# A change to a kernel

A Trainium2 kernel in Tile. Each change is traced through the code before it is run; then its result is given, and at the end why.

## The inputs

From the reference program:

~~~python
D_MODEL = 1024
BATCH = 1
SEQ = 512
DEPTH = 2
GRID_W = 64
CTX_LEN = 256
MIX_W = D_MODEL
FN_W = MIX_W // 4
FN_GROUPS = 4
FN_GD = FN_W // FN_GROUPS
NA_HD = 64
NA_W = 3 * MIX_W // 8
NA_HEADS = NA_W // NA_HD
NA_KH = 8
NA_KW = 16
GLA_HEADS = 4
GLA_V_W = MIX_W - FN_W - NA_W
GLA_DV = GLA_V_W // GLA_HEADS
GLA_QK_W = GLA_V_W // 2
GLA_DK = GLA_QK_W // GLA_HEADS
GLA_RANK = 16
GLA_GATE_NORM = 16.0
GLA_CHUNK = 64
ROPE_BASE = 10000.0
D_FF = ((8 * D_MODEL // 3 + 255) // 256) * 256
N_IN = FN_W + 3 * NA_W + 2 * GLA_QK_W + 2 * GLA_V_W + 2 * GLA_RANK
EPS = 1e-6
kernel_name = "hybrid_fnet_natten_gla_prefix_block"
F32 = jnp.float32
_drawn_inputs = setup_inputs
def setup_inputs(seed: int = 0) -> dict:
    key = jax.random.key(seed)
    ks = jax.random.split(key, 20)
    nrm = lambda k, shape, s: jax.random.normal(k, shape, F32) * s
    return {
        "x": nrm(ks[0], (BATCH, SEQ, D_MODEL), 1.0),
        "c": nrm(ks[1], (BATCH, D_MODEL), 1.0),
        "ctx": nrm(ks[2], (BATCH, CTX_LEN, D_MODEL), 1.0),
        "c_ctx": nrm(ks[3], (D_MODEL,), 1.0),
        "ada_w": nrm(ks[4], (DEPTH, D_MODEL, 6 * D_MODEL), 0.5 * D_MODEL ** -0.5),
        "ada_b": nrm(ks[5], (DEPTH, 6 * D_MODEL), 0.01),
        "norm_mix": 1.0 + nrm(ks[6], (DEPTH, D_MODEL), 0.02),
        "norm_ffn": 1.0 + nrm(ks[7], (DEPTH, D_MODEL), 0.02),
        "w_in": nrm(ks[8], (DEPTH, D_MODEL, N_IN), D_MODEL ** -0.5),
        "fnet_w": nrm(ks[9], (DEPTH, FN_W, FN_W), FN_W ** -0.5),
        "na_q_norm": 1.0 + nrm(ks[10], (DEPTH, NA_HD), 0.02),
        "na_k_norm": 1.0 + nrm(ks[11], (DEPTH, NA_HD), 0.02),
        "na_rpb": nrm(ks[12], (DEPTH, NA_HEADS, 2 * NA_KH - 1, 2 * NA_KW - 1), 0.1),
        "gla_alpha_w": nrm(ks[13], (DEPTH, 2, GLA_RANK, GLA_QK_W), GLA_RANK ** -0.5),
        "gla_alpha_b": nrm(ks[14], (DEPTH, 2, GLA_QK_W), 0.1),
        "gla_o_norm": 1.0 + nrm(ks[15], (DEPTH, GLA_DV), 0.02),
        "w_out": nrm(ks[16], (DEPTH, MIX_W, D_MODEL), MIX_W ** -0.5),
        "ffn_w1": nrm(ks[17], (DEPTH, D_MODEL, D_FF), D_MODEL ** -0.5),
        "ffn_w3": nrm(ks[18], (DEPTH, D_MODEL, D_FF), D_MODEL ** -0.5),
        "ffn_w2": nrm(ks[19], (DEPTH, D_FF, D_MODEL), D_FF ** -0.5),
    }
def setup_inputs(seed=0):
    import zlib
    import numpy as np
    out = dict(_drawn_inputs(seed))
    spreads = {}
    factors = {'ada_b': 3.68,
     'norm_mix': 7.434,
     'norm_ffn': 6.552,
     'na_q_norm': 8.0,
     'na_k_norm': 8.0,
     'na_rpb': 8.0,
     'gla_alpha_b': 7.155,
     'gla_o_norm': 8.0}
    for name, (base, spread) in spreads.items():
        noise = np.random.default_rng([zlib.crc32(name.encode()), seed]).standard_normal(out[name].shape)
        drawn = base * np.exp(spread * noise) if base else spread * noise
        out[name] = __import__('jax').numpy.asarray(drawn.astype(out[name].dtype))
    for name, factor in factors.items():
        out[name] = (out[name] * factor).astype(out[name].dtype)
    return out
~~~

## The kernel

This version passes the check below.

~~~python
from contextlib import ExitStack
import numpy as np
import concourse.bacc as bacc
import concourse.bass as bass
import concourse.tile as tile
from concourse import mybir
from concourse.bass_utils import run_bass_kernel_spmd
F32 = mybir.dt.float32
F32R = mybir.dt.float32r
U32 = mybir.dt.uint32
AF = mybir.ActivationFunctionType
ALU = mybir.AluOpType
AX = mybir.AxisListType.X
PSUM = bass.MemoryType.PSUM
DM = 1024
KD = 8
TL, TC = 512, 256
DEPTH = 2
NFF = 22
EPS = 1e-6
NEG = -1e30
FF_PARTS = ((0, 8), (8, 15), (15, 22))
def _consts():
    f = np.float32
    c = {}
    c["ident"] = np.eye(128, dtype=f)
    s = np.arange(128)[:, None]
    t = np.arange(128)[None, :]
    same = (s // 64) == (t // 64)
    c["tri"] = np.stack([same & (s <= t), same & (s > t), same & (s >= t), same & (s < t)], 1).astype(f)
    c["msk"] = np.stack([same & (t >= s), same & (t <= s)], 1).astype(f)
    c["ind"] = (np.arange(128)[:, None] // 64 == np.arange(2)[None, :]).astype(f)
    pos = np.arange(TL)
    inv = 10000.0 ** (-np.arange(12) / 12.0)
    cs = np.zeros((TL, 2, 2, 24))
    for half, p in enumerate((pos // 64, pos % 64)):
        ang = (p[:, None].astype(f) * inv.astype(f)[None, :]).astype(np.float64)
        cs[:, 0, half, :12] = np.cos(ang)
        cs[:, 0, half, 12:] = np.cos(ang)
        cs[:, 1, half, :12] = -np.sin(ang)
        cs[:, 1, half, 12:] = np.sin(ang)
    c["rope"] = cs.reshape(4, 128, 2, 48).transpose(1, 0, 2, 3).astype(f)
    i = np.arange(64)
    th = 2 * np.pi * ((i[:, None] * i[None, :]) % 64) / 64
    d64 = np.zeros((2, 128, 128))
    for b in range(2):
        sl = slice(64 * b, 64 * b + 64)
        d64[0, sl, sl] = np.cos(th) / 8.0
        d64[1, sl, sl] = -np.sin(th) / 8.0
    c["d64"] = d64.transpose(1, 0, 2).astype(f)
    for nm, L in (("dftl", TL), ("dftc", TC)):
        i = np.arange(L)
        th = 2 * np.pi * ((i[:, None] * i[None, :]) % L) / L
        m = np.stack([np.cos(th), np.sin(th)]) / np.sqrt(L)
        c[nm] = m.reshape(2, L // 256, 2, 128, L).transpose(0, 1, 3, 2, 4).astype(f)
    return c
def _rpb_index():
    out = np.full((2, 128, 256), -1, np.int64)
    for q in range(128):
        for k in range(256):
            blk, r2, ck = k // 128, (k % 128) // 16, k % 16
            r, cq = q // 16, 8 + q % 16
            kc = 16 * blk + ck
            if cq - 8 <= kc < cq + 8:
                out[0, q, k] = (r2 - r + 7) * 31 + (kc - cq + 15)
            piece, r, c8 = q // 64, (q % 64) // 8, q % 8
            if blk == piece:
                cq = c8 if piece == 0 else 56 + c8
                kc = ck if piece == 0 else 48 + ck
                dc = min(max(kc - cq, -15), 15)
                out[1, q, k] = (r2 - r + 7) * 31 + dc + 15
    return out
def _layout(inp):
    a = {k: np.asarray(v) for k, v in inp.items()}
    f = np.float32
    h = dict(_consts())
    kp = lambda w: w.reshape(KD, 128, -1).transpose(1, 0, 2)
    h["xt"] = kp(a["x"][0].T)
    h["cxt"] = kp(a["ctx"][0].T)
    h["cc"] = kp(np.stack([a["c"][0], a["c_ctx"]], 1))
    w = a["ada_w"].reshape(DEPTH, KD, 128, 3, 2048)
    h["adaw"] = w.transpose(0, 3, 1, 2, 4)
    h["adab"] = a["ada_b"].reshape(DEPTH, 48, 128).transpose(0, 2, 1)
    h["nmix"] = a["norm_mix"].reshape(DEPTH, KD, 128).transpose(0, 2, 1)
    h["nffn"] = a["norm_ffn"].reshape(DEPTH, KD, 128).transpose(0, 2, 1)
    w = a["w_in"]
    pts = np.cumsum([256, 384, 384, 384, 192, 192, 384, 384, 32])
    fx, nq, nk, nv, gq, gk, gv, gg, ga = np.split(w, pts[:-1], axis=2)
    tm = lambda z: z.reshape(DEPTH, 4, 2, 128, -1).transpose(0, 1, 3, 2, 4)
    h["wfx"] = tm(fx)
    h["wg0"] = tm(np.concatenate([gq, gk, ga], 2))
    h["wg"] = np.stack([tm(z) for z in (gv, gg, nk, nv, nq)], 1)
    h["fnw"] = a["fnet_w"].reshape(DEPTH, 2, 128, 256).transpose(0, 2, 1, 3)
    g = np.stack([a["na_q_norm"], a["na_k_norm"]], 2)
    h["nag"] = np.concatenate([g, g], 1)
    rp = np.concatenate([a["na_rpb"].reshape(DEPTH, 6, 465), np.full((DEPTH, 6, 1), NEG, f)], 2)
    h["rpb"] = rp[:, :, _rpb_index()].transpose(0, 1, 3, 2, 4)
    al = np.zeros((DEPTH, 33, 2, 192), f)
    al[:, 0:16, 0] = a["gla_alpha_w"][:, 0]
    al[:, 16:32, 1] = a["gla_alpha_w"][:, 1]
    al[:, 32] = a["gla_alpha_b"]
    h["alpha"] = al.reshape(DEPTH, 33, 384)
    h["ogain"] = np.tile(a["gla_o_norm"], (1, 4)).reshape(DEPTH, 1, 384)
    w = a["w_out"].reshape(DEPTH, KD, 128, 4, 256)
    h["woa"] = w[:, [5, 6, 7, 0, 1]].transpose(0, 3, 2, 1, 4)
    h["wob"] = w[:, 2:5].transpose(0, 3, 2, 1, 4)
    w = np.stack([a["ffn_w1"], a["ffn_w3"]], 1).reshape(DEPTH, 2, KD, 128, NFF, 128)
    h["w13"] = w.transpose(0, 4, 3, 1, 2, 5)
    w = a["ffn_w2"].reshape(DEPTH, NFF, 128, 4, 2, 128).transpose(0, 3, 2, 4, 1, 5)
    for i, (p, q) in enumerate(FF_PARTS):
        h[f"w2{i}"] = w[:, :, :, :, p:q]
    return {k: np.ascontiguousarray(v, dtype=f) for k, v in h.items()}
def hybrid_kernel(tc, d, out, dbg=None):
    nc = tc.nc
    ctx = ExitStack()
    V, S, G, T = nc.vector, nc.scalar, nc.gpsimd, nc.tensor
    def pool(stack, name, side=None, bufs=1, space=None):
        kw = {"space": space} if space is not None else {}
        if side:
            kw["side"] = side
        return stack.enter_context(tc.tile_pool(name=name, bufs=bufs, reuse_waits="tile", **kw))
    uid = [0]
    def mk(p, shape, dt=F32, tag=None, bufs=None):
        uid[0] += 1
        kw = {}
        if bufs:
            kw["bufs"] = bufs
        return p.tile(shape, dt, tag=tag or f"u{uid[0]}", name=f"{tag or 'u'}_{uid[0]}", **kw)
    def dump(name, ap):
        if dbg and name in dbg:
            nc.sync.dma_start(out=dbg[name], in_=ap)
    psp = pool(ctx, "psum", space=PSUM)
    PA = lambda: mk(psp, [128, 512], F32, "a", 3)
    PB = lambda: mk(psp, [128, 512], F32, "b", 3)
    PM = lambda: mk(psp, [128, 512], F32, "m", 2)
    turn = [0]
    def dense(kinds):
        turn[0] += 1
        return {"a": PA, "b": PB, "m": PM}[kinds[turn[0] % len(kinds)]]()
    def mm(o, l, r, start, stop):
        T.matmul(o, lhsT=l, rhs=r, start=start, stop=stop, skip_group_check=True)
    def mm3(o, lh, ll, rh, rl, start, stop):
        mm(o, lh, rh, start, False)
        mm(o, ll, rh, False, False)
        mm(o, lh, rl, False, stop)
    def tt(e, o, a, b, op):
        e.tensor_tensor(out=o, in0=a, in1=b, op=op)
    def stt(o, a, s, b, op0, op1):
        V.scalar_tensor_tensor(out=o, in0=a, scalar=s, in1=b, op0=op0, op1=op1)
    def act(o, i, f=AF.Identity, **kw):
        S.activation(out=o, in_=i, func=f, **kw)
    def split(src, h, l):
        act(h, src, AF.Copy)
        tt(V, l, src, h.bitcast(F32), ALU.subtract)
    cp = pool(ctx, "const", "left")
    def const(name, shape, dt=F32):
        t = mk(cp, shape, dt)
        nc.sync.dma_start(out=t, in_=d[name])
        return t
    c32 = mk(cp, [128, KD, 32])
    G.memset(c32, 0.0)
    cin = mk(cp, [128, KD, 2])
    nc.sync.dma_start(out=cin, in_=d["cc"])
    cth = mk(cp, [128, KD, 2])
    act(cth, cin, AF.Tanh, scale=0.5)
    cu = mk(cp, [128, KD, 2])
    stt(cu, cth, 1.0, cin, ALU.add, ALU.mult)
    V.tensor_scalar(out=c32[:, :, 0:2], in0=cu, scalar1=0.5, scalar2=None, op0=ALU.mult)
    ident = const("ident", [128, 128])
    ones = mk(cp, [128, 128])
    V.memset(ones, 1.0)
    mhalf = mk(cp, [128, 8])
    V.memset(mhalf, -0.5)
    def open_x(l, srcl, srcc):
        st_ = ExitStack()
        xp = pool(st_, f"x{l}", "left")
        xl = [mk(xp, [128, TL]) for _ in range(KD)]
        xc = [mk(xp, [128, TC]) for _ in range(KD)] if srcc is not None else None
        for k in range(KD):
            if xc:
                nc.scalar.dma_start(out=xc[k], in_=srcc[:, k])
            nc.scalar.dma_start(out=xl[k], in_=srcl[:, k])
        return st_, xl, xc
    xst, xl, xc = open_x("in", d["xt"], d["cxt"])
    modT = [mk(cp, [128, 2, 48]) for _ in range(DEPTH)]
    smod = [mk(cp, [128, 2, 2, KD]) for _ in range(DEPTH)]
    def ada(l, q, rawp, bufs, PS):
        ps = PS()
        for k in range(KD):
            w = mk(rawp, [128, 4, 512], F32, "adaw", bufs)
            nc.sync.dma_start(out=w, in_=d["adaw"][l, q, k])
            for j in range(4):
                mm(ps[32 * j:32 * j + 32, :], c32[:, k, :], w[:, j, :], k == 0, k == KD - 1)
        sb = mk(rawp, [128, 512], F32, "adas", 1)
        act(sb, ps, AF.Copy)
        tp = PS()
        for i in range(4):
            T.transpose(tp[:, 128 * i:128 * i + 128], sb[:, 128 * i:128 * i + 128], ident)
        v = tp.rearrange("p (i j s) -> p s i j", i=4, j=4)
        for s in range(2):
            tt(V, modT[l][:, s, 16 * q:16 * q + 16].rearrange("p (j i) -> p i j", i=4), v[:, s],
               adab[l][:, 16 * q:16 * q + 16].rearrange("p (j i) -> p i j", i=4), ALU.add)
            if q == 0:
                stt(smod[l][:, s, 0], modT[l][:, s, 8:16], 1.0, nmix[l], ALU.add, ALU.mult)
            if q == 2:
                stt(smod[l][:, s, 1], modT[l][:, s, 32:40], 1.0, nffn[l], ALU.add, ALU.mult)
    adab, nmix, nffn = [], [], []
    for l in range(DEPTH):
        for lst, nm, n in ((adab, "adab", 48), (nmix, "nmix", KD), (nffn, "nffn", KD)):
            t = mk(cp, [128, n])
            nc.sync.dma_start(out=t, in_=d[nm][l])
            lst.append(t)
    drp = pool(ctx, "scratch", space=bass.MemoryType.DRAM)
    def norm_mod(xs, n, sc, sh, hs, tp):
        big = lambda tag, bufs: mk(tp, [128, TL], F32, tag, bufs)[:, :n]
        acc = big("nacc", 1)
        act(acc, xs[0], AF.Square)
        for k in range(1, KD):
            sq = big("nsq", 2)
            act(sq, xs[k], AF.Square)
            tt(V, acc, acc, sq, ALU.add)
        nt = n // 128
        sp = PA()
        for t in range(nt):
            mm(sp[:, t:t + 1], acc[:, 128 * t:128 * t + 128], ones[:, 0:1], t == 0, True)
        ms = mk(tp, [128, 4], F32, "nms", 2)
        V.tensor_scalar(out=ms[:, :nt], in0=sp[:, :nt], scalar1=1.0 / DM, scalar2=EPS, op0=ALU.mult, op1=ALU.add)
        rs = mk(tp, [128, 4], F32, "nrs", 2)
        tt(G, rs[:, :nt], ms[:, :nt], mhalf[:, :nt], ALU.pow)
        dg = big("ndg", 1).rearrange("p (a b) -> p a b", b=128)
        tt(V, dg, ident[:, None, :].to_broadcast([128, nt, 128]), rs[:, :nt, None].to_broadcast([128, nt, 128]),
           ALU.mult)
        rb = PA()
        mm(rb[:, :n], ones, dg.rearrange("p a b -> p (a b)"), True, True)
        for k in range(KD):
            t_ = big("nt", 2)
            stt(t_, xs[k], sc[:, k:k + 1], rb[:, :n], ALU.mult, ALU.mult)
            act(hs[k][:, 0], t_, AF.Identity, bias=sh[:, k:k + 1])
            stt(hs[k][:, 1], t_, sh[:, k:k + 1], hs[k][:, 0].bitcast(F32), ALU.add, ALU.subtract)
    def wload(p, src, shape, rb=2, hb=2, cap=None):
        n = int(np.prod(shape))
        cap = cap or n
        r = mk(p, [128, cap], F32, "raw", rb)[:, :n]
        nc.sync.dma_start(out=r, in_=src)
        hh = mk(p, [128, cap], F32R, "wh", hb)[:, :n]
        ll = mk(p, [128, cap], F32R, "wl", hb)[:, :n]
        split(r, hh, ll)
        pat = {2: "p (a b) -> p a b", 3: "p (a b c) -> p a b c"}[len(shape)]
        kw = dict(zip("abc", shape))
        return hh.rearrange(pat, **kw), ll.rearrange(pat, **kw)
    tri = const("tri", [128, 4, 128])
    msk = const("msk", [128, 2, 128])
    ind = const("ind", [128, 2])
    rope = const("rope", [128, 4, 2, 48])
    d64 = const("d64", [128, 2, 128])
    def lconst(nm, l, shape):
        t = mk(cp, shape, F32, "l_" + nm, 1)
        src = d[nm][l]
        nc.sync.dma_start(out=t, in_=src.to_broadcast(shape) if nm == "ogain" else src)
        return t
    for l in range(DEPTH):
        last = l == DEPTH - 1
        ctx_q = not last
        tiles = [0, 1, 2, 3, 4, 5]
        qtiles = tiles if ctx_q else tiles[2:]
        scr = {n: mk(drp, [TL + TC, 384], F32, f"scr_{n}{l}") for n in "kvqg"}
        p1 = ExitStack()
        hp = pool(p1, f"h{l}", "right")
        wp = pool(p1, f"w{l}", "right")
        hl = [mk(hp, [128, 2, TL], F32R) for _ in range(KD)]
        hc = [mk(hp, [128, 2, TC], F32R) for _ in range(KD)]
        nst_ = ExitStack()
        np0 = pool(nst_, f"n{l}", "left")
        if l == 0:
            ada(0, 0, np0, 4, PA)
        norm_mod(xc, TC, smod[l][:, 1, 0], modT[l][:, 1, 0:8], hc, np0)
        norm_mod(xl, TL, smod[l][:, 0, 0], modT[l][:, 0, 0:8], hl, np0)
        nst_.close()
        xst.close()
        alpha = lconst("alpha", l, [33, 384])
        nag = lconst("nag", l, [128, 2])
        qg = mk(cp, [128, 1], F32, "qg", 1)
        stt(qg, nag[:, 0:1], 0.125, nag[:, 1:2], ALU.mult, ALU.mult)
        ogb = lconst("ogain", l, [128, 384])
        fnw = lconst("fnw", l, [128, 2, 256])
        tp = pool(p1, f"t{l}", "right")
        zst, gst, s1 = ExitStack(), ExitStack(), ExitStack()
        zp = pool(zst, f"z{l}", "left")
        gp = pool(gst, f"gla{l}", "left")
        s1p = pool(s1, f"gs{l}", "left")
        def ht(k, part, i):
            if i < 2:
                return hc[k][:, part, 128 * i:128 * i + 128]
            return hl[k][:, part, 128 * i - 256:128 * i - 128]
        def wgroup(src, cols):
            return [wload(wp, src[i], (2, cols), 2, 5, 832) for i in range(4)]
        def group(src, cols, specs, evac):
            w = wgroup(src, cols)
            for i, c0 in specs:
                ps = dense("mb")[:, :cols - c0]
                for k in range(KD):
                    wh, wl = w[k // 2]
                    mm3(ps, ht(k, 0, i), ht(k, 1, i), wh[:, k % 2, c0:], wl[:, k % 2, c0:], k == 0, k == KD - 1)
                evac(i, ps)
        gqk = {}
        gv = {i: mk(gp, [128, 384], F32, f"gv{i}") for i in tiles}
        aT = mk(gp, [33, 768])
        V.memset(aT[32:33, :], 1.0)
        def ev_qk(i, ps):
            gqk[i] = mk(gp, [128, 8, 48], F32, "gqk", 6)
            ga = mk(tp, [128, 32], F32, "ga", 2)
            if i >= 2:
                raw = mk(tp, [128, 8, 48], F32, "raw_qk", 1)
                act(raw.rearrange("p a b -> p (a b)"), ps[:, :384], AF.Copy)
                act(ga, ps[:, 384:416], AF.Copy)
                t = i - 2
                t1 = mk(tp, [128, 8, 48], F32, "rp1", 1)
                t2 = mk(tp, [128, 8, 48], F32, "rp2", 1)
                cb = rope[:, t, 0][:, None, :].to_broadcast([128, 8, 48])
                tt(G, t1, raw, cb, ALU.mult)
                r4 = raw.rearrange("p a (h u w) -> p a h u w", h=2, u=2)
                o4 = t2.rearrange("p a (h u w) -> p a h u w", h=2, u=2)
                s4 = rope[:, t, 1].rearrange("p (h u w) -> p h u w", h=2, u=2)
                for u in range(2):
                    tt(G, o4[:, :, :, u], r4[:, :, :, 1 - u],
                       s4[:, None, :, u].to_broadcast([128, 8, 2, 12]), ALU.mult)
                tt(G, gqk[i], t1, t2, ALU.add)
            else:
                c0 = 0 if ctx_q else 192
                act(gqk[i].rearrange("p a b -> p (a b)")[:, c0:], ps[:, 0:384 - c0], AF.Copy)
                act(ga, ps[:, 384 - c0:416 - c0], AF.Copy)
            tps = PA()
            T.transpose(tps[:32, 0:128], ga, ident)
            act(aT[0:32, 128 * i:128 * i + 128], tps[:32, 0:128], AF.Copy)
        both = [(i, 0) for i in tiles]
        qonly = [(i, 0) for i in qtiles]
        group(d["wg0"][l], 416, [(i, 0 if i in qtiles else 192) for i in tiles], ev_qk)
        group(d["wg"][l, 0], 384, both, lambda i, ps: act(gv[i], ps, AF.Copy))
        npad = 2
        kend = [mk(s1p, [128, 8, 64]) for _ in range(npad)]
        glp = [mk(s1p, [128, 8, 64]) for _ in range(npad)]
        qin = {i: mk(gp, [128, 8, 64]) for i in qtiles}
        kin = {i: mk(gp, [128, 8, 64]) for i in qtiles}
        for t in kend + glp + list(qin.values()) + list(kin.values()):
            G.memset(t[:, :, 48:64], 0.0)
        st = {c: mk(gp, [128, 4, 96]) for c in range(12)}
        dec = mk(gp, [128, 6, 4, 2])
        v3 = lambda a: a.rearrange("p (a b) -> p a b", b=48)
        v4 = lambda a: a.rearrange("p (s a b) -> p s a b", s=2, a=4)
        p4 = lambda a: a[:, :, 0:48].rearrange("p (s a) b -> p s a b", s=2)
        for n, i in enumerate(tiles):
            zps = PA()[:, :384]
            mm(zps, aT[:, 128 * i:128 * i + 128], alpha, True, True)
            ab = mk(s1p, [128, 384], F32, "ab", 2)
            act(ab, zps, AF.Abs)
            act(ab, ab, AF.Exp, scale=-1.0)
            act(ab, ab, AF.Ln, bias=1.0)
            gl = glp[n % npad]
            stt(gl[:, :, 0:48], v3(zps), 0.0, v3(ab), ALU.min, ALU.subtract)
            dps = PA()
            for dp in range(4):
                mm(dps[:, 2 * dp:2 * dp + 2], gl[:, 2 * dp:2 * dp + 2, :].rearrange("p a b -> p (a b)"), ind,
                   dp == 0, True)
            act(dec[:, i].rearrange("p a b -> p (a b)"), dps[:, 0:8], AF.Exp, scale=1.0 / 16)
            bs = PA()[:, :384]
            for dr in range(2):
                mm(v3(bs)[:, 4 * dr:4 * dr + 4], tri[:, 2 * dr + 1], gl[:, 4 * dr:4 * dr + 4, 0:48], dr == 0, True)
            ee = mk(s1p, [128, 384], F32, "ee", 1)
            act(ee, bs, AF.Exp, scale=1.0 / 16)
            kb = gqk[i][:, 4:8][:, None].to_broadcast([128, 2, 4, 48])
            ke = kend[n % npad]
            tt(V, p4(ke), kb, v4(ee), ALU.mult)
            if i in qtiles:
                bi = PA()[:, :384]
                for dr in range(2):
                    mm(v3(bi)[:, 4 * dr:4 * dr + 4], tri[:, 2 * dr], gl[:, 4 * dr:4 * dr + 4, 0:48], dr == 0, True)
                eb = mk(s1p, [128, 384], F32, "eb", 1)
                act(eb, bi, AF.Exp, scale=1.0 / 16)
                en = mk(s1p, [128, 384], F32, "en", 1)
                act(en, bi, AF.Exp, scale=-1.0 / 16)
                qb = gqk[i][:, 0:4][:, None].to_broadcast([128, 2, 4, 48])
                tt(V, p4(qin[i]), qb, v4(eb), ALU.mult)
                tt(V, p4(kin[i]), kb, v4(en), ALU.mult)
            for ch in range(2):
                rows = slice(64 * ch, 64 * ch + 64)
                kv = PA()[:, :384]
                for dp in range(4):
                    for hh in range(2):
                        h = 2 * (dp % 2) + hh
                        mm(kv[64 * hh:64 * hh + 64, 96 * dp:96 * dp + 96], ke[rows, 2 * dp + hh],
                           gv[i][rows, 96 * h:96 * h + 96], dp == 0, True)
                act(st[2 * i + ch].rearrange("p a b -> p (a b)"), kv, AF.Copy)
        order = [list(range(12)), [3, 2, 1, 0] + list(range(11, 3, -1))]
        for n in range(1, 12):
            for dr in range(2):
                c, pr = order[dr][n], order[dr][n - 1]
                for pa in range(2):
                    dp = 2 * dr + pa
                    stt(st[c][:, dp], st[pr][:, dp], dec[:, c // 2, dp, c % 2:c % 2 + 1], st[c][:, dp],
                        ALU.mult, ALU.add)
        prev = [{order[dr][n]: order[dr][n - 1] for n in range(1, 12)} for dr in range(2)]
        def headnorm(dst, ps):
            sq = mk(tp, [128, 384], F32, "hsq", 1)
            act(sq, ps, AF.Square)
            ss = mk(tp, [128, 6], F32, "hss", 2)
            V.tensor_reduce(out=ss, in_=sq.rearrange("p (h e) -> p h e", h=6), op=ALU.add, axis=AX)
            V.tensor_scalar(out=ss, in0=ss, scalar1=1.0 / 64, scalar2=EPS, op0=ALU.mult, op1=ALU.add)
            rs = mk(tp, [128, 6], F32, "hrs", 2)
            tt(G, rs, ss, mhalf[:, :6], ALU.pow)
            tt(V, dst.rearrange("p (h e) -> p h e", h=6), ps.rearrange("p (h e) -> p h e", h=6),
               rs[:, :, None].to_broadcast([128, 6, 64]), ALU.mult)
        def ev_scr(nm):
            def ev(i, ps):
                dst = mk(tp, [128, 384], F32, "nst", 2)
                if nm in "kq":
                    headnorm(dst, ps)
                elif nm == "v":
                    act(dst, ps, AF.Copy)
                else:
                    th = mk(tp, [128, 384], F32, "gth", 1)
                    act(th, ps, AF.Tanh, scale=0.5)
                    stt(th, th, 1.0, ps, ALU.add, ALU.mult)
                    tt(G, dst, th, ogb, ALU.mult)
                nc.sync.dma_start(out=scr[nm][128 * i:128 * i + 128], in_=dst)
            return ev
        group(d["wg"][l, 1], 384, qonly, ev_scr("g"))
        group(d["wg"][l, 2], 384, both, ev_scr("k"))
        group(d["wg"][l, 3], 384, both, ev_scr("v"))
        group(d["wg"][l, 4], 384, qonly, ev_scr("q"))
        zl = [mk(zp, [128, 2, TL], F32R) for _ in range(2)]
        zc = [mk(zp, [128, 2, TC], F32R) for _ in range(2)] if ctx_q else None
        w = wgroup(d["wfx"][l], 256)
        for m in range(2):
            sl = slice(128 * m, 128 * m + 128)
            for (hs, n, z) in ((hc, TC, zc), (hl, TL, zl)):
                if z is None:
                    continue
                ps = dense("mb")[:, :n]
                for k in range(KD):
                    wh, wl = w[k // 2]
                    mm3(ps, wh[:, k % 2, sl], wl[:, k % 2, sl], hs[k][:, 0], hs[k][:, 1], k == 0, k == KD - 1)
                split(ps, z[m][:, 0], z[m][:, 1])
        p1.close()
        s1.close()
        if l == 0:
            dump("gv2", gv[2])
        yst = ExitStack()
        yp = pool(yst, f"y{l}", "right")
        ygl = [mk(yp, [128, 2, 3, 128], F32R) for _ in range(4)]
        ygc = [mk(yp, [128, 2, 3, 128], F32R) for _ in range(2)] if ctx_q else None
        yfl = [mk(yp, [128, 2, TL], F32R) for _ in range(2)]
        yfc = [mk(yp, [128, 2, TC], F32R) for _ in range(2)] if ctx_q else None
        s2 = ExitStack()
        s2p = pool(s2, f"gt{l}", "left")
        fst = ExitStack()
        fp = pool(fst, f"f{l}", "right")
        attm = [mk(s2p, [128, 2, 2, 128]) for _ in range(2)]
        attb = [mk(s2p, [128, 2, 2, 128]) for _ in range(2)]
        for t in attm + attb:
            G.memset(t, 0.0)
        for n, i in enumerate(qtiles):
            gu = mk(s2p, [128, 384], F32, "gu", 2)
            nc.sync.dma_start(out=gu, in_=scr["g"][128 * i:128 * i + 128])
            kT = mk(s2p, [128, 4, 128], F32, "kT", 2)
            qT = mk(s2p, [128, 4, 128], F32, "qT", 2)
            for src, dst, sc in ((kin[i], kT, 1.0), (qin[i], qT, 48.0 ** -0.5)):
                ps = PB()
                for dp in range(4):
                    T.transpose(ps[:, 128 * dp:128 * dp + 128], src[:, 2 * dp:2 * dp + 2].rearrange("p a b -> p (a b)"),
                                ident)
                act(dst.rearrange("p a b -> p (a b)"), ps, AF.Copy, scale=sc)
            am = [attm[n % 2], attb[n % 2]]
            for hh in range(2):
                r = slice(64 * hh, 64 * hh + 64)
                at = PA()
                for dp in range(4):
                    mm(at[:, 128 * dp:128 * dp + 128], kT[r, dp], qT[r, dp], dp == 0, True)
                for dr in range(2):
                    V.copy_predicated(am[dr][:, hh], msk[:, dr].bitcast(U32)[:, None].to_broadcast([128, 2, 128]),
                                      at[:, 256 * dr:256 * dr + 256].rearrange("p (a b) -> p a b", a=2))
            asum = mk(s2p, [128, 2, 2, 128], F32, "asum", 2)
            tt(G, asum, am[0], am[1], ALU.add)
            sq = mk(s2p, [128, 384], F32, "osq", 1)
            oo = []
            for hh in range(2):
                r = slice(64 * hh, 64 * hh + 64)
                o = PB()[:, :192]
                oo.append(o)
                for pa in range(2):
                    h = 2 * pa + hh
                    mm(o[:, 96 * pa:96 * pa + 96], asum[:, hh, pa], gv[i][:, 96 * h:96 * h + 96], pa == 0, False)
                for dr in range(2):
                    for pa in range(2):
                        dp = 2 * dr + pa
                        for ch in range(2):
                            c = 2 * i + ch
                            if c in prev[dr]:
                                mm(o[64 * ch:64 * ch + 64, 96 * pa:96 * pa + 96], qT[r, dp, 64 * ch:64 * ch + 64],
                                   st[prev[dr][c]][r, dp], False, dr == 1)
                act(sq[:, 192 * hh:192 * hh + 192], o, AF.Square)
            ss = mk(s2p, [128, 4], F32, "oss", 2)
            V.tensor_reduce(out=ss, in_=sq.rearrange("p (h e) -> p h e", h=4), op=ALU.add, axis=AX)
            V.tensor_scalar(out=ss, in0=ss, scalar1=4.0 / 96, scalar2=4.0 * EPS, op0=ALU.mult, op1=ALU.add)
            rs = mk(s2p, [128, 4], F32, "ors", 2)
            tt(G, rs, ss, mhalf[:, :4], ALU.pow)
            y = mk(s2p, [128, 384], F32, "oy", 2)
            for hh in range(2):
                for pa in range(2):
                    h, j = 2 * pa + hh, 2 * hh + pa
                    sl = slice(96 * h, 96 * h + 96)
                    stt(y[:, sl], oo[hh][:, 96 * pa:96 * pa + 96], rs[:, j:j + 1], gu[:, sl], ALU.mult, ALU.mult)
            yt = PA()
            for m in range(3):
                T.transpose(yt[:, 128 * m:128 * m + 128], y[:, 128 * m:128 * m + 128], ident)
            dst = ygc[i] if i < 2 else ygl[i - 2]
            split(yt[:, 0:384].rearrange("p (a b) -> p a b", a=3), dst[:, 0], dst[:, 1])
        mw = mk(fp, [128, 2, 2, 512], F32R)
        for k in range(2):
            ps = PM()
            for c in range(2):
                mm(ps[:, 256 * c:256 * c + 256], d64[:, c], fnw[:, k], c == 0, True)
            split(ps, mw[:, 0, k], mw[:, 1, k])
        for (z, n, nm, yf) in ((zc, TC, "dftc", yfc), (zl, TL, "dftl", yfl)):
            if z is None:
                continue
            nt = n // 128
            abt = []
            for t in range(nt):
                ps = PM()
                for k in range(2):
                    sl = slice(128 * t, 128 * t + 128)
                    mm3(ps, z[k][:, 0, sl], z[k][:, 1, sl], mw[:, 0, k], mw[:, 1, k], k == 0, k == 1)
                a = mk(fp, [128, 2, 512], F32R, "ab", 4)
                split(ps, a[:, 0], a[:, 1])
                abt.append(a)
            ps = [PM()[:, :n] for _ in range(2)]
            for u in range(nt // 2):
                for c in range(2):
                    dh, dl = wload(fp, d[nm][c, u], (2, n), 1, 2, 1024)
                    for t2 in range(2):
                        t = 2 * u + t2
                        for m in range(2):
                            sl = slice(256 * c + 128 * m, 256 * c + 128 * m + 128)
                            mm3(ps[m], abt[t][:, 0, sl], abt[t][:, 1, sl], dh[:, t2], dl[:, t2],
                                t == 0 and c == 0, t == nt - 1 and c == 1)
            for m in range(2):
                split(ps[m], yf[m][:, 0], yf[m][:, 1])
        if l == 0:
            ada(0, 1, fp, 1, PM)
        fst.close()
        s2.close()
        gst.close()
        zst.close()
        xst, xl, xc = open_x(l, xsrc, d["cxt"] if ctx_q else None) if l else open_x(l, d["xt"], d["cxt"])
        ynp = pool(yst, f"yn{l}", "right")
        ynl = [mk(ynp, [128, 2, TL], F32R) for _ in range(3)]
        ync = [mk(ynp, [128, 2, TC], F32R) for _ in range(3)] if ctx_q else None
        wop = pool(yst, f"wo{l}", "right")
        nst = ExitStack()
        np_ = pool(nst, f"na{l}", "left")
        kn, vn, qn = {}, {}, {}
        for nm, dst in (("k", kn), ("v", vn), ("q", qn)):
            grid = scr[nm][TC:].rearrange("(r c) f -> r c f", r=8)
            for j in range(6):
                if nm == "q" and j >= 4 and not ctx_q:
                    continue
                t = dst[j] = mk(np_, [128, 384], F32, f"{nm}n{j}")
                if j >= 4:
                    nc.sync.dma_start(out=t, in_=scr[nm][128 * j - 512:128 * j - 384])
                elif nm != "q":
                    nc.sync.dma_start(out=t, in_=grid[:, 16 * j:16 * j + 16])
                elif j < 3:
                    nc.sync.dma_start(out=t, in_=grid[:, 8 + 16 * j:24 + 16 * j])
                else:
                    for g in range(2):
                        nc.sync.dma_start(out=t[64 * g:64 * g + 64], in_=grid[:, 56 * g:56 * g + 8])
        for pr in range(3):
            heads = (2 * pr, 2 * pr + 1)
            cols = slice(128 * pr, 128 * pr + 128)
            BI = {}
            for h in heads:
                bi = mk(np_, [128, 3, 256], F32, "bias", 2)
                nc.sync.dma_start(out=bi[:, 0:2], in_=d["rpb"][l, h])
                G.memset(bi[:, 2], 0.0)
                BI[h] = bi
            def heads_T(src, j0, nj, hi, lo, gain):
                ps = PB()[:, :128 * nj]
                for j in range(nj):
                    T.transpose(ps[:, 128 * j:128 * j + 128], src[j0 + j][:, cols], ident)
                if gain is None:
                    split(ps, hi, lo)
                else:
                    act(hi, ps, AF.Copy, scale=gain)
                    stt(lo, ps, gain, hi.bitcast(F32), ALU.mult, ALU.subtract)
            qt = mk(np_, [128, 2, 768 if ctx_q else 512], F32R, "qt", 2)
            kt_ = mk(np_, [128, 2, 768], F32R, "kt", 2)
            for (j0, nj) in ((0, 4), (4, 2)):
                sl = slice(128 * j0, 128 * (j0 + nj))
                heads_T(kn, j0, nj, kt_[:, 0, sl], kt_[:, 1, sl], None)
                if j0 == 0 or ctx_q:
                    heads_T(qn, j0, nj, qt[:, 0, sl], qt[:, 1, sl], qg)
            def scores(o, hh, q0, k, start, stop):
                r = slice(64 * hh, 64 * hh + 64)
                mm3(o, qt[r, 0, q0:q0 + 128], qt[r, 1, q0:q0 + 128], k(kt_[r, 0]), k(kt_[r, 1]), start, stop)
            def probs_T(p):
                ps = PB()
                for j in range(4):
                    T.transpose(ps[:, 128 * j:128 * j + 128], p[:, 128 * j:128 * j + 128], ident)
                pT = mk(np_, [128, 4, 128], F32, "pT", 3)
                turn[0] += 1
                if turn[0] % 2:
                    act(pT.rearrange("p a b -> p (a b)"), ps, AF.Copy)
                else:
                    V.tensor_copy(pT.rearrange("p a b -> p (a b)"), ps)
                return pT
            yps = PM()
            for b in range(4):
                PT = {}
                for h in heads:
                    sp = PA()
                    if b < 3:
                        loc = lambda k: k[:, 128 * b:128 * b + 256]
                    else:
                        loc = lambda k: k[:, 0:512].rearrange("p (a b) -> p a b", a=4)[:, 0::3]
                    scores(sp[:, 0:256], h % 2, 128 * b, loc, True, True)
                    scores(sp[:, 256:512], h % 2, 128 * b, lambda k: k[:, 512:768], False, True)
                    mx = mk(np_, [128, 1], F32, "mx", 4)
                    s = mk(np_, [128, 512], F32, "s", 2)
                    v = 0 if b < 3 else 1
                    V.tensor_tensor_reduce(out=s.rearrange("p (a b) -> p a b", a=2),
                                           in0=sp.rearrange("p (a b) -> p a b", a=2),
                                           in1=BI[h][:, v::2 - v][:, 0:2], op0=ALU.add, op1=ALU.max,
                                           scale=1.0, scalar=-3e38, accum_out=mx)
                    nm = mk(np_, [128, 1], F32, "nm", 4)
                    G.tensor_scalar(out=nm, in0=mx, scalar1=-1.0, scalar2=None, op0=ALU.mult)
                    p = mk(np_, [128, 512], F32, "p", 2)
                    sm = mk(np_, [128, 1], F32, "sml", 4)
                    act(p, s, AF.Exp, bias=nm, accum_out=sm)
                    rc = mk(np_, [128, 1], F32, "rcl", 4)
                    V.reciprocal(out=rc, in_=sm)
                    V.tensor_scalar(out=p, in0=p, scalar1=rc, scalar2=None, op0=ALU.mult)
                    PT[h] = probs_T(p)
                blks = ((b, b + 1) if b < 3 else (0, 3)) + (4, 5)
                for kt in range(4):
                    for h in heads:
                        hh = h % 2
                        mm(yps[64 * hh:64 * hh + 64, 128 * b:128 * b + 128],
                           vn[blks[kt]][:, 64 * h:64 * h + 64], PT[h][:, kt], kt == 0, kt == 3)
            src = yps[:, 0:384].rearrange("p (b r c) -> p r b c", b=3, r=8)
            hi = ynl[pr][:, 0].rearrange("p (r c) -> p r c", r=8)
            lo = ynl[pr][:, 1].rearrange("p (r c) -> p r c", r=8)
            mid = lambda a: a[:, :, 8:56].rearrange("p r (b c) -> p r b c", b=3)
            split(src, mid(hi), mid(lo))
            src = yps[:, 384:512].rearrange("p (g r c) -> p g r c", g=2, r=8)
            edge = lambda a: a.rearrange("p r (g c) -> p g r c", g=8)[:, 0::7]
            split(src, edge(hi), edge(lo))
            if ctx_q:
                yps = PM()
                for h in heads:
                    sp = PA()
                    for t in range(2):
                        scores(sp[:, 256 * t:256 * t + 256], h % 2, 512 + 128 * t, lambda k: k[:, 512:768], t == 0, True)
                    s3 = sp.rearrange("p (a b) -> p a b", a=2)
                    nm = mk(np_, [128, 2], F32, "nmx", 4)
                    V.tensor_reduce(out=nm, in_=s3, op=ALU.max, axis=AX, negate=True)
                    p = mk(np_, [128, 512], F32, "p", 2)
                    sm = mk(np_, [128, 2], F32, "sm", 4)
                    for t in range(2):
                        act(p[:, 256 * t:256 * t + 256], s3[:, t], AF.Exp, bias=nm[:, t:t + 1],
                            accum_out=sm[:, t:t + 1])
                    rc = mk(np_, [128, 2], F32, "rc", 4)
                    V.reciprocal(out=rc, in_=sm)
                    for t in range(2):
                        V.tensor_scalar(out=p[:, 256 * t:256 * t + 256], in0=p[:, 256 * t:256 * t + 256],
                                        scalar1=rc[:, t:t + 1], scalar2=None, op0=ALU.mult)
                    pT = probs_T(p)
                    hh = h % 2
                    for kt in range(2):
                        mm(yps[64 * hh:64 * hh + 64, 0:256], vn[4 + kt][:, 64 * h:64 * h + 64], pT[:, kt::2],
                           kt == 0, kt == 1)
                split(yps[:, 0:256], ync[pr][:, 0], ync[pr][:, 1])
        gm = lambda s, k: modT[l][:, s, 16 + k:17 + k]
        def wout(src, nk, nm, yl, yc, kinds):
            for mc in range(8 // nm):
                wh, wl = wload(wop, src[mc], (nk, 128 * nm), 2, 2, 1280)
                for mi in range(nm):
                    m = mc * nm + mi
                    sl = slice(128 * mi, 128 * mi + 128)
                    for (n, ys, xs, s) in ((TC, yc, xc, 1), (TL, yl, xl, 0)):
                        if ys is None:
                            continue
                        ps = dense(kinds)[:, :n]
                        if nk == 5:
                            for t in range(n // 128):
                                for j in range(3):
                                    o = ps[:, 128 * t:128 * t + 128]
                                    mm3(o, wh[:, j, sl], wl[:, j, sl], ys[0][t][:, 0, j], ys[0][t][:, 1, j],
                                        j == 0 and t == 0, False)
                            for j in range(2):
                                mm3(ps, wh[:, 3 + j, sl], wl[:, 3 + j, sl], ys[1][j][:, 0], ys[1][j][:, 1], False, j == 1)
                        else:
                            for j in range(3):
                                mm3(ps, wh[:, j, sl], wl[:, j, sl], ys[j][:, 0], ys[j][:, 1], j == 0, j == 2)
                        stt(xs[m], ps, gm(s, m), xs[m], ALU.mult, ALU.add)
        wout(d["woa"][l], 5, 2, (ygl, yfl), (ygc, yfc) if ctx_q else None, "m")
        if l == 0:
            ada(0, 2, wop, 2, PB)
        wout(d["wob"][l], 3, 2, ynl, ync, "mba")
        nst.close()
        yst.close()
        if l == 0:
            dump("x1", xl[0])
            dump("xc1", xc[0])
        p4_ = ExitStack()
        hp = pool(p4_, f"fh{l}", "right")
        gpool = pool(p4_, f"fg{l}", "right")
        wp = pool(p4_, f"fw{l}", "right")
        tp = pool(p4_, f"ft{l}", "right")
        hl = [mk(hp, [128, 2, TL], F32R) for _ in range(KD)]
        hc = [mk(hp, [128, 2, TC], F32R) for _ in range(KD)] if ctx_q else None
        nst_ = ExitStack()
        np0 = pool(nst_, f"fn{l}", "left")
        if ctx_q:
            norm_mod(xc, TC, smod[l][:, 1, 1], modT[l][:, 1, 24:32], hc, np0)
        norm_mod(xl, TL, smod[l][:, 0, 1], modT[l][:, 0, 24:32], hl, np0)
        nst_.close()
        if not last:
            xsrc = mk(drp, [128, KD, TL], F32, f"xs{l}")
        adst = ExitStack()
        adp = pool(adst, f"ad{l}", "left")
        streams = ([(TC, hc, xc, 1)] if ctx_q else []) + [(TL, hl, xl, 0)]
        for pi, (f0, f1) in enumerate(FF_PARTS):
            gs = {n: [] for n, _, _, _ in streams}
            for f in range(f0, f1):
                wh, wl = wload(wp, d["w13"][l, f], (2, KD, 128), 2, 2, 2048)
                for n, hs, xs, s in streams:
                    if n == TL:
                        p1_, p3_ = dense("abmbabma"), dense("abmbabma")
                    else:
                        bank = dense("abmbabma")
                        p1_, p3_ = bank[:, :n], bank[:, n:2 * n]
                    for wi, ps in ((0, p1_), (1, p3_)):
                        for k in range(KD):
                            mm3(ps, wh[:, wi, k], wl[:, wi, k], hs[k][:, 0], hs[k][:, 1],
                                k == 0 and (wi == 0 or n == TL), k == KD - 1)
                    t_ = mk(tp, [128, n], F32, f"ft{n}", 2)
                    act(t_, p1_, AF.Tanh, scale=0.5)
                    stt(t_, t_, 1.0, p1_, ALU.add, ALU.mult)
                    stt(t_, t_, 0.5, p3_, ALU.mult, ALU.mult)
                    g = mk(gpool, [128, 2, n], F32R, f"g{n}", 8)
                    split(t_, g[:, 0], g[:, 1])
                    gs[n].append(g)
            if not last:
                ada(l + 1, pi, adp, 1, PA)
            nf = f1 - f0
            for mc in range(4):
                wh, wl = wload(wp, d[f"w2{pi}"][l, mc], (2, nf, 128), 2, 2, 2048)
                for mi in range(2):
                    m = 2 * mc + mi
                    for n, hs, xs, s in streams:
                        ps = dense("abmbabma")[:, :n]
                        for f in range(nf):
                            mm3(ps, wh[:, mi, f], wl[:, mi, f], gs[n][f][:, 0], gs[n][f][:, 1], f == 0, f == nf - 1)
                        stt(xs[m], ps, modT[l][:, s, 40 + m:41 + m], xs[m], ALU.mult, ALU.add)
                        if pi == len(FF_PARTS) - 1 and n == TL:
                            nc.sync.dma_start(out=out[:, m] if last else xsrc[:, m], in_=xl[m])
        p4_.close()
        adst.close()
    xst.close()
    ctx.close()
_OUT = (128, KD, TL)
def kernel(**inputs):
    arrays = _layout(inputs)
    nc = bacc.Bacc("TRN2", target_bir_lowering=False, num_devices=1)
    d = {n: nc.dram_tensor(f"in_{n}", a.shape, F32, kind="ExternalInput").ap() for n, a in arrays.items()}
    out = nc.dram_tensor("out_t", _OUT, F32, kind="ExternalOutput").ap()
    with tile.TileContext(nc) as tc:
        hybrid_kernel(tc, d, out)
    r = run_bass_kernel_spmd(nc, [{f"in_{n}": a for n, a in arrays.items()}], core_ids=[0])
    o = r.results[0]["out_t"]
    return np.ascontiguousarray(o.transpose(2, 1, 0).reshape(1, TL, DM))
~~~

## The check

Each version is built for the chip and then run in the instruction-level simulator with its race detector on. The run must end, and the outputs must be finite and agree with the reference within bounds. A version can fail by a data race, a semaphore race, a deadlock, NaN or inf, wrong values, a read of memory that it has not written, or a refusal by the build. The simulator fills memory that was never written with NaN and refuses most reads of bytes that still belong to an earlier tile. Tile gives a tile its slot at its first write; tiles of one tag take their slots in the order in which the code first writes them, while other ready work may be reordered; a deadlock over slots is found when the kernel is built.

## Change 1, to the kernel above

~~~diff
--- before.py
+++ after.py
@@ -184,13 +184,25 @@
     xst, xl, xc = open_x("in", d["xt"], d["cxt"])
     modT = [mk(cp, [128, 2, 48]) for _ in range(DEPTH)]
     smod = [mk(cp, [128, 2, 2, KD]) for _ in range(DEPTH)]
-    def ada(l, q, rawp, bufs, PS):
-        ps = PS()
-        for k in range(KD):
+    def ada_steps(l, qs, rawp, bufs, PS):
+        chunks = [(q, k) for q in qs for k in range(KD)]
+        def load(q, k):
             w = mk(rawp, [128, 4, 512], F32, "adaw", bufs)
             nc.sync.dma_start(out=w, in_=d["adaw"][l, q, k])
+            return w
+        nxt = load(*chunks[0])
+        for n, (q, k) in enumerate(chunks):
+            yield
+            w, nxt = nxt, None
+            if k == 0:
+                ps = PS()
             for j in range(4):
                 mm(ps[32 * j:32 * j + 32, :], c32[:, k, :], w[:, j, :], k == 0, k == KD - 1)
+            if n + 1 < len(chunks):
+                nxt = load(*chunks[n + 1])
+            if k == KD - 1:
+                ada_finish(l, q, ps, rawp, PS)
+    def ada_finish(l, q, ps, rawp, PS):
         sb = mk(rawp, [128, 512], F32, "adas", 1)
         act(sb, ps, AF.Copy)
         tp = PS()
@@ -272,7 +284,8 @@
         nst_ = ExitStack()
         np0 = pool(nst_, f"n{l}", "left")
         if l == 0:
-            ada(0, 0, np0, 4, PA)
+            for _ in ada_steps(0, (0,), np0, 4, PA):
+                pass
         norm_mod(xc, TC, smod[l][:, 1, 0], modT[l][:, 1, 0:8], hc, np0)
         norm_mod(xl, TL, smod[l][:, 0, 0], modT[l][:, 0, 0:8], hl, np0)
         nst_.close()
@@ -288,6 +301,7 @@
         zp = pool(zst, f"z{l}", "left")
         gp = pool(gst, f"gla{l}", "left")
         s1p = pool(s1, f"gs{l}", "left")
+        steps = ada_steps(0, (1, 2), s1p, 1, PA) if l == 0 else iter(())
         def ht(k, part, i):
             if i < 2:
                 return hc[k][:, part, 128 * i:128 * i + 128]
@@ -302,12 +316,14 @@
                     wh, wl = w[k // 2]
                     mm3(ps, ht(k, 0, i), ht(k, 1, i), wh[:, k % 2, c0:], wl[:, k % 2, c0:], k == 0, k == KD - 1)
                 evac(i, ps)
+                if i % 2:
+                    next(steps, None)
         gqk = {}
         gv = {i: mk(gp, [128, 384], F32, f"gv{i}") for i in tiles}
         aT = mk(gp, [33, 768])
         V.memset(aT[32:33, :], 1.0)
         def ev_qk(i, ps):
-            gqk[i] = mk(gp, [128, 8, 48], F32, "gqk", 6)
+            gqk[i] = mk(gp, [128, 8, 48], F32, "gqk", 3)
             ga = mk(tp, [128, 32], F32, "ga", 2)
             if i >= 2:
                 raw = mk(tp, [128, 8, 48], F32, "raw_qk", 1)
@@ -351,7 +367,7 @@
         for n, i in enumerate(tiles):
             zps = PA()[:, :384]
             mm(zps, aT[:, 128 * i:128 * i + 128], alpha, True, True)
-            ab = mk(s1p, [128, 384], F32, "ab", 2)
+            ab = mk(s1p, [128, 384], F32, "ab", 1)
             act(ab, zps, AF.Abs)
             act(ab, ab, AF.Exp, scale=-1.0)
             act(ab, ab, AF.Ln, bias=1.0)
@@ -440,6 +456,8 @@
                     wh, wl = w[k // 2]
                     mm3(ps, wh[:, k % 2, sl], wl[:, k % 2, sl], hs[k][:, 0], hs[k][:, 1], k == 0, k == KD - 1)
                 split(ps, z[m][:, 0], z[m][:, 1])
+        for _ in steps:
+            pass
         p1.close()
         s1.close()
         if l == 0:
@@ -545,8 +563,6 @@
                                 t == 0 and c == 0, t == nt - 1 and c == 1)
             for m in range(2):
                 split(ps[m], yf[m][:, 0], yf[m][:, 1])
-        if l == 0:
-            ada(0, 1, fp, 1, PM)
         fst.close()
         s2.close()
         gst.close()
@@ -703,8 +719,6 @@
                                 mm3(ps, wh[:, j, sl], wl[:, j, sl], ys[j][:, 0], ys[j][:, 1], j == 0, j == 2)
                         stt(xs[m], ps, gm(s, m), xs[m], ALU.mult, ALU.add)
         wout(d["woa"][l], 5, 2, (ygl, yfl), (ygc, yfc) if ctx_q else None, "m")
-        if l == 0:
-            ada(0, 2, wop, 2, PB)
         wout(d["wob"][l], 3, 2, ynl, ync, "mba")
         nst.close()
         yst.close()
@@ -728,6 +742,7 @@
             xsrc = mk(drp, [128, KD, TL], F32, f"xs{l}")
         adst = ExitStack()
         adp = pool(adst, f"ad{l}", "left")
+        steps = iter(()) if last else ada_steps(l + 1, (0, 1, 2), adp, 1, PA)
         streams = ([(TC, hc, xc, 1)] if ctx_q else []) + [(TL, hl, xl, 0)]
         for pi, (f0, f1) in enumerate(FF_PARTS):
             gs = {n: [] for n, _, _, _ in streams}
@@ -750,8 +765,7 @@
                     g = mk(gpool, [128, 2, n], F32R, f"g{n}", 8)
                     split(t_, g[:, 0], g[:, 1])
                     gs[n].append(g)
-            if not last:
-                ada(l + 1, pi, adp, 1, PA)
+                next(steps, None)
             nf = f1 - f0
             for mc in range(4):
                 wh, wl = wload(wp, d[f"w2{pi}"][l, mc], (2, nf, 128), 2, 2, 2048)
@@ -764,6 +778,8 @@
                         stt(xs[m], ps, modT[l][:, s, 40 + m:41 + m], xs[m], ALU.mult, ALU.add)
                         if pi == len(FF_PARTS) - 1 and n == TL:
                             nc.sync.dma_start(out=out[:, m] if last else xsrc[:, m], in_=xl[m])
+        for _ in steps:
+            pass
         p4_.close()
         adst.close()
     xst.close()
~~~

### Trace

1. The diff, hunk by hunk.
 - `ada` becomes generator `ada_steps` plus `ada_finish`. Tags `adaw`, `adas`; two banks from `PS`.
 - Layer 0, q=0 drains at once in `np0` with `adaw` bufs 4.
 - `steps` for (1,2) uses `s1p`, `adaw` bufs 1, bank tag "a".
 - `group` advances `steps` after odd `i`.
 - `gqk` goes from 6 to 3 slots, `ab` from 2 to 1.
 - `steps` is drained before `p1.close()`. The calls in `fp` and `wop` go.
 - FFN: steps for (0,1,2) of `l+1` in `adp`, one per `f`, drained before `p4_.close()`.

2. Generator trips. The first `next` runs `load(0)` and stops at `yield`. The second does chunk 0: `ps = PS()`, four matmuls with start, then `nxt = load(...)`. At chunk 7 (k=7) the stop matmuls come, then the load of chunk 8, then `ada_finish`. The last chunk issues no load and finishes. Each `w` is written by its DMA before its matmuls. With bufs 1, the load of chunk n+1 waits for the release after chunk n's matmuls, which are earlier in the code. `ps` is a generator local and keeps one bank per q. No cycle there.

3. Counts. Layer 0 has six calls of `group` with `i` = 1, 3, 5, so 18 nexts. Sixteen chunks need 17, so the last `finish` falls in the q group. In layer 1 the iterator is empty. In the FFN of layer 0, 22 nexts give 21 chunks of 24; the drain does three. Both drains precede the closing of `s1p` and `adp`.

4. Who reads what was moved? q=1 fills `modT` columns 16..31, q=2 columns 32..47 and `smod[...,1]`. `gm` reads 16+k in `wout`, the FFN norm reads 24:32 and `smod[l][:, s, 1]`, and the FFN residual reads 40+m. All come after the first half of the layer. `modT[1]` is complete before layer 1's norm. `adab` and `nffn` were loaded earlier. The values are the same sums in the same k order.

5. Banks. The open `ada` group sits in its own "a" bank, so the other groups' starts, which clear one bank times quadrants as the Trainium skill's PSUM page states, do not touch it. Its four outputs lie in four quadrants, each with its own start. Tag "a" order in layer 0: tps0..tps3, ada ps, tps4, tps5, then zps, dps, bs, bi, kv, kv of tile 0. In code order the ada bank stays held across the tile loop, because chunks 5 to 7 come in group "g". Two "a" banks remain. zps is released by the `stt` into `gl` and dps by its `Exp`; bs, bi and kv each have their own evacuation. None needs more than two live banks.

6. FFN banks. `dense("abmbabma")` can hand out two "a" for p1 and p3 (positions 7 and 0). With one "a" held by ada, two are left, which suffices. The readers `act` and `stt` never depend on ada. `ada_finish` takes one more "a" after earlier ones are released. Closed.

7. `gqk` at 3 slots: does it lock? All six tiles are written in `ev_qk`, before the tile loop that reads them. gqk0 to gqk2 take the slots. gqk3 is first written by `tt(G, gqk[i], t1, t2, ALU.add)` and needs gqk0's release, after `ke`, `qin`, `kin` of tile 0. What does tile 0 need? zps0 stands behind tps5 in tag "a", so `ga` of i=4 and i=5 must be written while gqk3 is stuck.

8. Trips under that blockage.
 - i=3: raw, t1, t2 are written; t1 and t2 are held; raw3 is released; `ga` and tps3 proceed.
 - i=4: raw4 and ga4 are written, so its bank is free; `t1` is stuck on the single `rp1` slot, raw4 is held, tps4 proceeds.
 - i=5: raw5 cannot be written because `raw_qk` has one slot. But `act(ga, ps[:, 384:416], AF.Copy)` reads only the bank and has two slots that the transposes release. So ga5, tps5 and `aT` for tile 5 proceed if ready work passes the stuck `act(raw...)` on ScalarE; such reordering is allowed.

9. Does the bank held by i=5 block the gv group? From `turn` = 1 the kinds run b, m, b, m, b, m, so i=5 holds an "m" bank of two. The gv group needs "m" for its tiles 1, 3, 5, one after another in the other slot, each released by `act(gv[i], ps, AF.Copy)`. The weights: `wh` has five slots, wg0 holds four until the matmuls of i=5, which do not wait on `gqk`. So gv0 arrives.

10. Tile 0 then runs: zps0, `ab`, gl, bs, `ke`, `qin`, `kin`. The memsets on GpSimd are ready work beside the stuck add. gqk0 is released, gqk3 is written, t1 and raw4 move on; tile 1 frees gqk1 for gqk4; tile 2 frees gqk2 for gqk5, and raw5 has been written by then. Tile 3 reads gqk3. In layer 1, tiles 0 and 1 read only columns from 192 on, which were written. A strict program order per engine would have stuck at the GpSimd add, but the order is not strict.

11. `ab` with one slot: its next `Abs` waits for tile n's `stt` into `gl`, earlier in the chain. That is only a delay.

12. Space in layer 0's first half, bytes per partition.
 - `cp`: 14656. `zp`: 8192 + 4096 = 12288.
 - `gp`: gv 9216, aT 3072, gqk 4608, qin and kin 24576, st 18432, dec 192, together 60096.
 - `s1p`: kend and glp 8192, ab, ee, eb, en 6144, adaw 8192, adas 2048, together 24576.
 - `hp`: 49152. `wp`: 6656 + 16640 + 16640 = 39936. `tp`: 11136.
 - Total 211840. The limit by the Trainium skill's SBUF page is about 208 KiB. It fits by about 1,000 bytes; the version before stood at 207744. The slot cuts in `gqk` and `ab` (6144) are what make it fit. The page's "about" leaves some risk.
 The FFN adds nothing: `adp` has the same two tags. `fp` and `wop` shrink.

13. Legality. No operand kind is new: the DMA goes from the sync queue to SBUF, matmuls take SBUF operands, the evacuation is on ScalarE. The `steps` name is bound before `group` is called.

14. Weighing. No missing write, no altered value, no unordered access was found. The riskiest new access is the write of gqk3 into gqk0's slot. It closes through `act(ga, ps[:, 384:416], AF.Copy)`, which lets tps5 and so zps0 go ahead. The remaining doubts are the scheduler passing the stuck instructions and the about 1,000 bytes of slack. The forecast is a pass, with a slot deadlock as the next likeliest result and a refusal for space behind it.

Verdict before the run: it passes the check (chance of passing: 70 in 100).

### Result

The version deadlocked.

~~~text
DeadlockException: Deadlock detected!
Tile l_alpha_1442_9190 (needed by I-9191, InstDMACopy from kernel.py::271) is waiting for a slot of tag 'l_alpha' of pool 'const' (bufs=1); all of that tag's slots are held by l_alpha_112_364.
Tile qg_1444_9194 (needed by I-9195, InstTensorScalarPtr from kernel.py::149) is waiting for a slot of tag 'qg' of pool 'const' (bufs=1); all of that tag's slots are held by qg_114_368.
Tile gqk_153_548 (needed by I-558, InstTensorTensor from kernel.py::147) is waiting for a slot of tag 'gqk' of pool 'gla0' (bufs=3); all of that tag's slots are held by gqk_137_443, gqk_141_475, gqk_146_509.
Tile rp1_165_599 (needed by I-601, InstTensorTensor from kernel.py::147) is waiting for a slot of tag 'rp1' of pool 't0' (bufs=1); all of that tag's slots are held by rp1_156_553.
Tile rp2_166_600 (needed by I-602, InstTensorTensor from kernel.py::147) is waiting for a slot of tag 'rp2' of pool 't0' (bufs=1); all of that tag's slots are held by rp2_157_554.
Tile raw_qk_171_635 (needed by I-636, InstActivation from kernel.py::151) is waiting for a slot of tag 'raw_qk' of pool 't0' (bufs=1); all of that tag's slots are held by raw_qk_164_596.
Tile adaw_344_1564 (needed by I-1565, InstDMACopy from kernel.py::191) is waiting for a slot of tag 'adaw' of pool 'gs0' (bufs=1); all of that tag's slots are held by adaw_318_1454.
Tile raw_597_2949 (needed by I-2950, InstDMACopy from kernel.py::256) is waiting for a slot of tag 'raw' of pool 'f0' (bufs=1); all of that tag's slots are held by raw_594_2931.
Tile wh_595_2933 (needed by I-2935, InstActivation from kernel.py::151) is waiting for a slot of tag 'wh' of pool 'f0' (bufs=2); all of that tag's slots are held by wh_589_2897, wh_592_2915.
Tile m_587_2894 (needed by I-2904, InstMatmult from kernel.py::141) is waiting for a slot of tag 'm' of pool 'psum' (bufs=2); all of that tag's slots are held by m_168_608, m_586_2893.
[cut]
~~~

## Trying a fix

`gqk_153_548` is tile 3's; its three slots are held by tiles 0 to 2. Its add therefore never frees `rp1_156_553` and `rp2_157_554`, `raw_qk_164_596` (tile 4) stays, and `raw_qk_171_635` (tile 5) cannot start; tile 5's bank `m_168_608` stays held. By count, `adaw_344_1564` follows the q=2 bank, queued in tag "a" behind the tile loop. So the loop, the only reader that frees `gqk`, is stuck. Likely `act(ga, ps[:, 384:416], AF.Copy)` is kept behind the stuck `raw` copy of the same bank, withholding tps5 and zps0; the message is cut there. The line `"gqk", 3` set it off. A repair must give all six tiles slots without more space: `ab`, `ee`, `eb` and `en` have successive lives, so one slot serves them.

~~~diff
--- before.py
+++ after.py
@@ -324,5 +324,5 @@
         V.memset(aT[32:33, :], 1.0)
         def ev_qk(i, ps):
-            gqk[i] = mk(gp, [128, 8, 48], F32, "gqk", 3)
+            gqk[i] = mk(gp, [128, 8, 48], F32, "gqk", 6)
             ga = mk(tp, [128, 32], F32, "ga", 2)
             if i >= 2:
@@ -368,5 +368,5 @@
             zps = PA()[:, :384]
             mm(zps, aT[:, 128 * i:128 * i + 128], alpha, True, True)
-            ab = mk(s1p, [128, 384], F32, "ab", 1)
+            ab = mk(s1p, [128, 384], F32, "ee", 1)
             act(ab, zps, AF.Abs)
             act(ab, ab, AF.Exp, scale=-1.0)
@@ -391,7 +391,7 @@
                 for dr in range(2):
                     mm(v3(bi)[:, 4 * dr:4 * dr + 4], tri[:, 2 * dr], gl[:, 4 * dr:4 * dr + 4, 0:48], dr == 0, True)
-                eb = mk(s1p, [128, 384], F32, "eb", 1)
+                eb = mk(s1p, [128, 384], F32, "ee", 1)
                 act(eb, bi, AF.Exp, scale=1.0 / 16)
-                en = mk(s1p, [128, 384], F32, "en", 1)
+                en = mk(s1p, [128, 384], F32, "ee", 1)
                 act(en, bi, AF.Exp, scale=-1.0 / 16)
                 qb = gqk[i][:, 0:4][:, None].to_broadcast([128, 2, 4, 48])
~~~

With six slots no `gqk` write waits for the tile loop. Three more slots cost 4608 bytes and the shared tag returns 4608, so the total stays 211840. In the shared slot `ab` ends at the `stt` into `gl`, `ee` at `ke`, `eb` at `qin` and `en` at `kin`, each before the next first write, so no cycle arises. Remaining risks are the about 1,000 bytes of slack and a second fault in the bank held by the generator or in the FFN; a pass is likelier. Chance of passing: 82 in 100.

The patched version passed the check.

The run confirms that six `gqk` slots remove the cycle and that the shared tag holds and fits; where tag "a" stopped stays a guess, and the patched version was not run on a chip. It cures the fault, giving up the `gqk` cut and any overlap among `ab`, `ee`, `eb` and `en`. "A repair must give all six tiles slots" is too strong: the tile loop's body could instead run after each `ev_qk`, with its setup and the group that writes `gv`, which the body reads, placed before. The words "successive lives" and "each before the next first write" do not hold for `eb` and `en`: the code writes `en` before the `tt` into `qin`, the last reader of `eb`. One slot serves both because that `tt`, on VectorE, does not need `en` and can run while the first write of `en` waits for the slot.

## Why change 1 failed

A slot returns only after its tile's last access, here its last reader, as the code and the message show. Where more tiles are written ahead of the first reader than the tag has slots, that reader has to be able to run while the later writes wait. Here its `zps` came after the `tps` banks of all six tiles in tag "a". Before the change, six slots protected the same order.

On a chip. The build stops while the instructions are being ordered, so no program exists and nothing reaches a chip.

The trace in hindsight. Step 7 found the right blockage: three slots, and `zps0` behind `tps5` in tag "a". Step 8 then closed it with "proceed if ready work passes the stuck `act(raw...)` on ScalarE; such reordering is allowed". That work may be reordered does not mean that this escape will be taken, and the forecast rested on `act(ga, ps[:, 384:416], AF.Copy)` slipping past a blocked instruction of the same evacuation.

Step 10's "Tile 0 then runs" and "raw5 has been written by then" are contradicted: in the message the first three `gqk` tiles still hold their slots and tile 5's `raw_qk` still waits for one. Step 14's "It closes through `act(ga, ps[:, 384:416], AF.Copy)`" rests on the same escape. The printed code showed six producers ahead of the first reader with `bufs` 3, and that reader's `zps0` behind the last producer's `tps5` in tag "a", which made a deadlock the likelier forecast.

Step 9's count holds: i=5 does take an "m" bank. Step 12's sums hold too: the patched version moves 4608 bytes from `s1p` to `gp`, keeps the same total of 211840, and is not refused for space.

To carry over. When a change lowers a tag's `bufs`, count how many of its tiles the code writes before the first one's last reader; if that exceeds the slots and that reader, or anything it needs, stands behind the blocked producers, through its inputs or through the order of another tag, do not count on reordering to break the cycle.
